# A change to a kernel

A Trainium2 kernel in Tile. Each change is traced through the code before it is run; then its result is given, and at the end why.

## The inputs

From the reference program:

~~~python
D_MODEL = 1024
BATCH = 1
SEQ = 256
DEPTH = 2
POOL_WINDOWS = (2, 4, 8, 16)
POOL_GROUP = 64
POOL_WIDTH = POOL_GROUP * len(POOL_WINDOWS)
ATTN_HEADS = 4
ATTN_HEAD_DIM = 64
ATTN_WIDTH = ATTN_HEADS * ATTN_HEAD_DIM
IDX_HEADS = 8
IDX_DIM = 64
TOPK_MAX = 256
Q_BLOCK = 128
HGRN_HEADS = 4
HGRN_EXPAND = 128
HGRN_HEAD_V = 128
HGRN_KW = HGRN_HEADS * HGRN_EXPAND
HGRN_VW = HGRN_HEADS * HGRN_HEAD_V
HGRN_CHUNK = 64
KEY_MAX = 1.0 - 1e-6
REL_BUCKETS = 32
REL_MAX_DIST = 128
D_FF = 2816
N_SUB = 3
DN_ALPHA = (2 * DEPTH) ** 0.25
DN_BETA = (8 * DEPTH) ** -0.25
LN_EPS = 1e-5
RMS_EPS = 1e-6
MIX_WIDTH = POOL_WIDTH + ATTN_WIDTH + HGRN_VW
MIX_IN_WIDTHS = (POOL_WIDTH, ATTN_WIDTH, ATTN_WIDTH, ATTN_WIDTH, IDX_HEADS * IDX_DIM, IDX_DIM, IDX_HEADS,
                 HGRN_KW, HGRN_KW, HGRN_VW, HGRN_VW, 3 * D_MODEL)
MIX_IN_WIDTH = sum(MIX_IN_WIDTHS)
MIX_SPLITS = tuple(int(s) for s in np.cumsum(MIX_IN_WIDTHS)[:-1])
GRID_W = 64
CTX_LEN = 256
N_ODD = DEPTH // 2
def setup_inputs(seed=0):
    out = dict(first_inputs(seed))
    for name, value in second_inputs(seed + 1).items():
        if name != "x":
            out[name + "_2"] = value
    return out
def setup_inputs(seed=0):
    import zlib
    import numpy as np
    out = dict(_drawn_inputs(seed))
    spreads = {}
    factors = {'b_ada': 4.404,
     'pool_scale': 8.0,
     'hgrn_lb': 8.0,
     'hgrn_norm_g': 8.0,
     'norm_ffn_g_2': 3.151,
     'ffn_conv_b_2': 7.749,
     'gla_ab_2': 8.0,
     'ml_conv_b_2': 8.0,
     'gla_norm_g_2': 7.296,
     'ml_norm_g_2': 4.635,
     'ssd_conv_b_2': 7.152,
     'ssd_d_2': 8.0,
     'ssd_norm_g_2': 3.626}
    for name, (base, spread) in spreads.items():
        noise = np.random.default_rng([zlib.crc32(name.encode()), seed]).standard_normal(out[name].shape)
        drawn = base * np.exp(spread * noise) if base else spread * noise
        out[name] = jnp.asarray(drawn.astype(out[name].dtype))
    for name, factor in factors.items():
        out[name] = (out[name] * factor).astype(out[name].dtype)
    return out
~~~

## The kernel

This version passes the check below. Parts that the changes do not touch are left out, as marked.

~~~python
import math
from contextlib import ExitStack
from itertools import chain, cycle, islice
import numpy as np
import concourse.bass as bass
import concourse.tile as tile
from concourse import mybir
from concourse._compat import with_exitstack
F32 = mybir.dt.float32
F32R = mybir.dt.float32r
U8 = mybir.dt.uint8
AF = mybir.ActivationFunctionType
OP = mybir.AluOpType
AX = mybir.AxisListType
T = 256
D = 1024
KT = 8
DFF = 2816
FT = DFF // 128
ALPHA = 4.0 ** 0.25
LEVELS = (2, 4, 8, 16, 32, 64, 128)
NEG = -3.0e38
# ... lines 23 to 29 stand in the diff
EVEN_OFF = dict(gq=0, gk=256, gv=512, gg=1024, mq=1536, mk=2048, mv=2560, mo=3072, mg=3584)
MIX_OFF = dict(a=0, q=256, k=512, v=768, qi=1024, ki=1536, wi=1600, hq=1608, hf=2120, hi=2632, hg=3144, gates=3656)
def _consts():
    u = np.arange(128)[:, None]
    t = np.arange(128)[None, :]
    f = lambda m: m.astype(np.float32)
    parts = dict(
        ident=f(u == t), flip=f(u + t == 127), off4=0.25 * f(u != t),
# ... lines 38 to 46 left out
        same = (u // L) == (t // L)
# ... lines 48 to 55 left out
    offs = {k: i * 128 for i, k in enumerate(parts)}
    both = dict(ones=np.ones((128, 128), np.float32), cf=f(u <= t), sf=f(u > t), cb=f(u >= t), sb=f(u < t))
    lev = np.concatenate(levf + levb + list(both.values()), axis=1)
    boffs = {k: 1792 + i * 128 for i, k in enumerate(both)}
# ... lines 60 to 76 left out
_COLV = (
    ("c", 8), ("c_2", 8), ("c_ctx_2", 8), ("b_ada", 144), ("ln_g", 48), ("ln_b", 48), ("mod_b_2", 96),
    ("norm_mix_g_2", 16), ("pool_scale", 4), ("ml_conv_b_2", 8), ("ffn_conv_w_2", 792), ("norm_ffn_g_2", 16), ("hgrn_norm_g", 8), ("gla_norm_g_2", 4),
# ... lines 80 to 82 left out
_COLO = {}
# ... lines 84 to 95 left out
class _K:
    def __init__(self, ctx, tc, I, out, dbg=None):
        self.ctx, self.tc, self.nc, self.I, self.out, self.dbg = ctx, tc, tc.nc, I, out, dbg or {}
        en = ctx.enter_context
        self.cp = en(tc.tile_pool(name="consts", bufs=1))
        self.wraw = en(tc.tile_pool(name="wraw", bufs=3))
        self.wsp = en(tc.tile_pool(name="wsplit", bufs=3))
        self.st = en(tc.tile_pool(name="stream", bufs=1))
        self.pp = en(tc.tile_pool(name="psum", bufs=2, space=bass.MemoryType.PSUM))
        self.dram = en(tc.tile_pool(name="scratch", bufs=1, space=bass.MemoryType.DRAM))
        self.gp = None
# ... lines 107 to 112 stand in the diff
            self.nc.gpsimd.dma_start(self.dbg[name], ap)
    def fill(self, units):
        self.credit += units
# ... lines 116 to 121 stand in the diff
    def weave(self, *gens):
        gens = [[g, n, 0] for g, n in gens]
        while gens:
            x = min(gens, key=lambda x: (x[2] + 0.5) / x[1])
            x[2] += 1
            try:
                next(x[0])
# ... lines 129 to 132 left out
    def mm(self, out, lhsT, rhs, start=True, stop=True):
        self.nc.tensor.matmul(out, lhsT, rhs, start=start, stop=stop)
    def ps(self, shape, tag="mm"):
        return self.pp.tile(shape, F32, tag=tag, name=tag, bufs=dict(mm=2, acc=3, aux=2, gv=1)[tag])
    def tt(self, out, a, b, op, eng=None):
        (eng or self.nc.vector).tensor_tensor(out=out, in0=a, in1=b, op=op)
    def mul(self, out, a, b, eng=None):
        self.tt(out, a, b, OP.mult, eng)
    def add(self, out, a, b, eng=None):
        self.tt(out, a, b, OP.add, eng)
    def sub(self, out, a, b, eng=None):
        self.tt(out, a, b, OP.subtract, eng)
    def stt(self, out, a, s, b, op0, op1, **kw):
        self.nc.vector.scalar_tensor_tensor(out, a, s, b, op0=op0, op1=op1, **kw)
    def ts(self, out, a, s1, s2=None, op0=OP.mult, op1=OP.bypass, eng=None):
        if s2 is None:
            (eng or self.nc.vector).tensor_scalar(out, a, s1, None, op0=op0)
        else:
            (eng or self.nc.vector).tensor_scalar(out, a, s1, s2, op0=op0, op1=op1)
    def act(self, out, a, f=AF.Copy, **kw):
        self.nc.scalar.activation(out, a, f, **kw)
    def silu2(self, out, p, th):
        self.act(th, p, AF.Tanh, scale=0.5)
        self.stt(out, th, 1.0, p, OP.add, OP.mult)
    def split(self, h, l, src, eng=None):
        self.act(h, src)
        self.sub(l, src, h.bitcast(F32), eng)
    def col(self, name, i, n=1):
        o = _COLO[name] + i
        return self.colv[:, o:o + n]
# ... lines 163 to 170 left out
    def rows(self, pool, src, n, tag, bufs=1):
        self.flush()
        t = pool.tile([128, n], F32, tag=tag, name=tag, bufs=bufs)
        self.nc.sync.dma_start(t, bass.AP(tensor=src.tensor, offset=src.offset, ap=[[0, 128], [1, n]]))
# ... lines 175 to 177 left out
    def setup(self):
        nc, I, cp = self.nc, self.I, self.cp
        self.small = cp.tile([128, _SMALL.shape[1]], F32, name="small")
        self.ones1 = cp.tile([128, 1], F32, name="ones1")
        nc.vector.memset(self.ones1, 1.0)
        self.ident = self.c("ident")
        self.mhalf = cp.tile([128, 8], F32, name="mhalf")
        nc.vector.memset(self.mhalf, -0.5)
        self.colv = cp.tile([128, _NCOL], F32, name="colv")
        self.cond = cp.tile([128, 24], F32, name="cond")
        with self.tc.tile_pool(name="start", bufs=4) as self.sup:
            self.mods = {(l, j): [cp.tile([128, 8], F32, name=f"m{q}{l}{j}") for q in "AB"] for l in range(2) for j in range(3)}
            self.gates = {k: self.dram.tile([1, D], F32, name=f"gate{k[0]}{k[1]}") for k in self.mods}
            loads = self.start_loads()
            next(loads)
            raw = self.sup.tile([128, 1, 128], F32, tag="vraw", name="vraw", bufs=1)
            self.vectors(0, 1, raw, [nc.scalar, nc.sync],
                         lambda: nc.scalar.dma_start(self.small[:, :128], I["c_small"][:, :128]))
# ... lines 196 to 202 stand in the diff
        raw = pool.tile([128, 16, 128], F32, tag="big", name="vraw", bufs=1)
        self.vectors(1, nb, raw, [nc.scalar])
        nc.sync.dma_start(self.small[:, 128:], I["c_small"][:, 128:])
        for n, k in (("hgrn_norm_g", 8), ("gla_norm_g_2", 4)):
            self.ts(self.col(n, 0, k), self.col(n, 0, k), 0.5)
        self.lev = cp.tile([128, _LEV.shape[1]], F32R, name="levr")
        self.mask = cp.tile([128, _MASK.shape[1]], U8, name="mask")
        for dst, src in ((self.lev, I["c_lev"]), (self.mask, I["c_mask"])):
            n = dst.shape[1]
            for o in range(0, n, 1024):
                m = min(1024, n - o)
# ... lines 214 to 228 stand in the diff
            src, o, r = self.I[name], _COLO[name], 0
            while r < size:
                b, q = divmod(o + r, 128)
                n = min(128 - q, size - r)
                m = (size - r) // 128 if n == 128 and b0 <= b else 1
                if b0 <= b < b1:
                    s = bass.AP(tensor=src.tensor, offset=src.offset + r * 128, ap=[[128, n], [128 * 128, m], [1, 128]])
                    engs[0].dma_start(raw[q:q + n, b - b0:b - b0 + m], s)
                    engs = engs[1:] + engs[:1]
                r += n * m
        if loads is not None:
            loads()
        for b in range(b0, b1, 4):
            p = self.ps([128, 512], "aux")
            n = min(512, _NCOL - b * 128, (b1 - b) * 128)
            for o in range(0, n, 128):
# ... lines 245 to 274 stand in the diff
        w = self.I["w_ada"][0]
        for h in range(2):
            for c in (1, 0):
                c0 = c * D + h * 512
                for k0 in range(0, KT, 4):
                    raw = self.sup.tile([128, 4, 512], F32, tag="sraw", name="sraw", bufs=8)
                    self.nc.sync.dma_start(raw, w[k0 * 128:(k0 + 4) * 128, c0:c0 + 512].rearrange("(a p) n -> p a n", p=128))
                    self.start += [(h, c, k0 + i, raw[:, i]) for i in range(4)]
                    yield
        self.x = self.st.tile([128, 2, D], F32, tag="r", name="r", bufs=1)
        self.nc.sync.dma_start(self.x, self.by_t(self.I["x"][0]))
    def start_mod(self, A, B):
        p = self.ps([128, 2, 8], "acc")
        for i, (h, c, k, raw) in enumerate(self.start):
            s = self.cond[:, k:k + 1]
            o = lambda j: p[:, c, h * 4 + j:h * 4 + j + 1]
            if k == 4:
                for j in range(4):
                    self.mm(o(j), raw[:, j * 128:(j + 1) * 128], s, i + j == 4, False)
            elif k == 0:
                acc = self.sup.tile([128, 512], F32, tag="sacc", name="sacc", bufs=4)
                self.act(acc, raw, AF.Copy, scale=s)
            else:
                self.stt(acc, raw, s, acc, OP.mult, OP.add)
            if k == KT - 1:
                for j in range(4):
# ... lines 301 to 325 stand in the diff
            late()
    def load(self, src, shape, prep=None):
        a, n = shape
        raw = self.wraw.tile([128, 2048], F32, tag="raw", name="raw")
        r = raw[:, :a * n].rearrange("p (a n) -> p a n", a=a)
        if prep is not None:
            prep(r)
        else:
            self.nc.sync.dma_start(r, src)
# ... lines 335 to 352 left out
    def kcols(self, w, c0, n):
        return w[:, c0:c0 + n].rearrange("(k p) n -> p k n", p=128)
    def prod_T(self, p, W, hT, ks=range(KT)):
        for k in ks:
            self.mm3(p, (W[0][:, k], W[1][:, k]), (hT.h[:, k], hT.l[:, k]), k == ks[0], k == ks[-1])
    def dense_T(self, hT, w, c0, n, evac, prep=None):
        for b in range(0, n, 256):
            m = min(256, n - b)
            r = self.load(self.kcols(w, c0 + b, m) if prep is None else None, (KT, m), prep)
# ... lines 362 to 368 left out
    def dense_rows(self, hT, w, c0, n, evac, prep=None):
        for b in range(0, n, 256):
            m = min(256, n - b)
            r = self.load(self.kcols(w, c0 + b, m) if prep is None else None, (KT, m), prep)
            ps = [self.ps([128, 256]) for _ in range(2)]
            for k0 in (0, 4):
                W = self.wsplit(r[:, k0:k0 + 4])
                for t in range(2):
                    s = slice(t * 128, t * 128 + 128)
                    for k in range(4):
                        kk = k0 + k
                        self.mm3(ps[t][:, :m], (hT.h[:, kk, s], hT.l[:, kk, s]), (W[0][:, k], W[1][:, k]),
                                 kk == 0, kk == KT - 1)
# ... lines 382 to 390 left out
        acc = {}
# ... lines 392 to 413 left out
        for k0 in range(0, KT, 2):
            p = self.ps([128, 2, T], "aux")
# ... lines 416 to 430 left out
        self.ts(out, var, eps, None, op0=OP.add)
# ... lines 432 to 434 left out
    def ffn(self, hT, w_in, w_out, post, tail, more):
        with self.tc.tile_pool(name="ffn", bufs=1) as fp:
            G = fp.tile([128, FT, T], F32R, name="gh")
            L = fp.tile([128, FT, T], F32R, name="gl")
            for j in range(0, FT, 2):
                rg = self.load(self.kcols(w_in, j * 128, 256), (KT, 256))
                ru = self.load(self.kcols(w_in, DFF + j * 128, 256), (KT, 256))
                more(fp, j)
                for i in range(2):
                    p = self.ps([128, 2, T])
                    m = slice(i * 128, i * 128 + 128)
                    for q, r in enumerate((rg, ru)):
# ... lines 447 to 450 left out
                    self.mul(g, s, p[:, 1])
                    self.split(G[:, j + i], L[:, j + i], g)
                    self.fill(2)
            self.run(self.dense_out(_Pair(G, L), FT, w_out, post()))
            tail(fp)
    def post_ln(self, i, x, Grow):
        r = self.st.tile([128, 2, D], F32, tag="r", name="r", bufs=1)
        stats = self.st.tile([128, 2, 2, 6], F32, tag="stats", name="stats", bufs=2)
        self.nc.sync.dma_start(r, x)
        G = self.rows(self.st, Grow, D, "G")
        for t in range(2):
            self.ts(r[:, t], r[:, t], ALPHA)
        def evac(h, t, acc):
            s = slice(h * 512, h * 512 + 512)
            u = self.tmp([128, 512])
            self.mul(u, acc, G[:, s])
            self.add(r[:, t, s], r[:, t, s], u)
            self.nc.vector.bn_stats(stats[:, t, h, :], r[:, t, s])
        def finish():
            mv = self.st.tile([128, 2, 4], F32, tag="mv", name="mv", bufs=2)
            for t in range(2):
                self.nc.vector.bn_aggr(mv[:, t, 0:2], stats[:, t])
                self.rstd(mv[:, t, 2:3], mv[:, t, 1:2], 1e-5)
                self.stt(mv[:, t, 3:4], mv[:, t, 0:1], -1.0, mv[:, t, 2:3], OP.mult, OP.mult)
                s = slice(0, 512)
                self.act(r[:, t, s], r[:, t, s], AF.Identity, scale=mv[:, t, 2:3], bias=mv[:, t, 3:4])
                s = slice(512, D)
                self.ts(r[:, t, s], r[:, t, s], mv[:, t, 2:3], mv[:, t, 3:4], OP.mult, OP.add)
            xn = self.dram.tile([128, 2, D], F32, name=f"xn{i}")
            def out(eng=self.nc.gpsimd):
                for h in range(2):
                    s = slice(h * 512, h * 512 + 512)
                    gb = self.st.tile([128, 2, 512], F32, tag="G", name="lngb", bufs=1)
                    for j, v in enumerate(("ln_g", "ln_b")):
                        src = self.I[v][i // 3, i % 3, s]
                        self.nc.sync.dma_start(gb[:, j], bass.AP(tensor=src.tensor, offset=src.offset, ap=[[0, 128], [1, 512]]))
                    for t in range(2):
                        self.mul(r[:, t, s], r[:, t, s], gb[:, 0], eng)
                        self.add(r[:, t, s], r[:, t, s], gb[:, 1], eng)
                        if i < 5:
                            self.nc.sync.dma_start(xn[:, t, s], r[:, t, s])
            return r, xn, out
        return evac, finish
    def first_mod(self, l, j):
# ... lines 495 to 508 stand in the diff
            self.operand(0)
            for i in range(n):
# ... lines 511 to 522 stand in the diff
            self.dump(f"x{(i - 1) // 3}{(i - 1) % 3}", x)
        st = {}
# ... lines 525 to 530 stand in the diff
            self.cur = st["f"]()
            if nxt:
                self.operand(i + 1)
            for part in PARKED[i] if i < len(PARKED) else ():
                self.run(self.park(part, pool))
        def more(pool, step):
# ... lines 537 to 552 left out
    def mix_setup(self):
        nc, I = self.nc, self.I
# ... lines 555 to 559 left out
        p = self.ps([128, 512], "aux")
        self.mm(p[:4, :384], oh[:32, 384:388], oh[:32, :384])
        row = self.tmp([128, 512])
        self.act(row[:4, :384], p[:4, :384])
        self.relrow = d = self.dram.tile([4, 384], F32, name="relrow")
        nc.sync.dma_start(d, row[:4, :384])
    def bias_setup(self):
        nc, d = self.nc, self.relrow
        hank = self.st.tile([128, 4, T], F32, tag="G", name="hank", bufs=1)
        nc.sync.dma_start(hank, bass.AP(tensor=d.tensor, offset=d.offset + 1, ap=[[1, 128], [384, 4], [1, T]]))
        for h in range(2):
            p = self.ps([128, 512], "aux")
            self.mm(p, self.c("flip"), hank[:, 2 * h:2 * h + 2].rearrange("p a b -> p (a b)"))
            self.act(self.relb[:, 2 * h:2 * h + 2].rearrange("p a b -> p (a b)"), p)
    def lower_bound(self):
        nc, I = self.nc, self.I
        e = self.st.tile([128, 2, 512], F32, tag="G", name="lbe", bufs=1)
        src = I["hgrn_lb"]
        nc.sync.dma_start(e, bass.AP(tensor=src.tensor, offset=src.offset, ap=[[0, 128], [512, 2], [1, 512]]))
# ... lines 579 to 584 left out
        self.mul(e, e, m[:, None, :].to_broadcast([128, 2, 512]))
        self.add(m, e[:, 0], e[:, 1])
        self.sub(m, m, e[:, 0])
        self.ts(self.omlb, m, -1.0, 1.0, OP.mult, OP.add)
    def mixer(self, l, hT, post, tail, more):
        I = self.I
        w = I["mix_w_in"][l]
        sgd = self.dram.tile([128, 24, T], F32, name=f"sg{l}")
        with self.tc.tile_pool(name="mix", bufs=1) as mp:
            YH = mp.tile([128, KT, T], F32R, name="yh")
            YL = mp.tile([128, KT, T], F32R, name="yl")
            with self.tc.tile_pool(name="mixin", bufs=1) as hp:
# ... lines 597 to 603 left out
            with self.tc.tile_pool(name="merge", bufs=1) as gp:
# ... lines 605 to 619 left out
        I = self.I
# ... lines 621 to 635 left out
                p2 = self.ps([128, T], "aux")
# ... lines 637 to 680 left out
            p = self.ps([128, 2, 2, 2, 64], "acc")
# ... lines 682 to 693 left out
                p = self.ps([128, 2, 128], "acc")
# ... lines 695 to 699 left out
    def hgrn_in(self, l, hT, w, hp):
        nc = self.nc
        key = hp.tile([128, 2, 512], F32, tag="key", name="hkey", bufs=1)
# ... lines 703 to 712 left out
        self.act(v, v, AF.Ln, scale=-1.0, bias=1.0)
# ... lines 714 to 720 left out
            p = self.ps([128, 2, T], "aux")
# ... lines 722 to 739 left out
                    p = self.ps([128, 512], "acc")
# ... lines 741 to 762 left out
            p = self.ps([128, 128], "acc")
            self.mm(p, Z[:, 0, 7], Z[:, 1, 7])
            self.act(S[:, 2], p)
            po = self.ps([128, 2, 128], "acc")
# ... lines 767 to 774 left out
    def head_norm(self, p, mult, eps=1e-6):
# ... lines 776 to 804 left out
        self.run(self.dense_T(hT, w, 0, 72, ev, prep=prep))
        self.run(self.dense_T(hT, w, MIX_OFF["qi"], 512, lambda i, p: self.act(qi[:, i], p)))
        p = self.ps([128, 2, 8], "aux")
# ... lines 808 to 811 left out
    def attention(self, a, hT, w, ap, YH, YL):
# ... lines 813 to 818 left out
        for t in (1, 0):
# ... lines 820 to 825 left out
                    p = self.ps([128, 2, T], "aux")
# ... lines 827 to 845 left out
            self.ts(sc[:, :n], sc[:, :n], LOWEST, None, OP.is_equal)
            self.ts(sc[:, :n], sc[:, :n], 1.0, BIG, OP.subtract, OP.mult)
# ... lines 848 to 850 left out
        yield from self.dense_T(hT, w, MIX_OFF["q"], 512, lambda i, p: self.act(qk[:, i], p))
        yield from self.dense_rows(hT, w, MIX_OFF["v"], 256, lambda b, m, t, p: self.act(v[:, t, b:b + m], p))
        for t in (1, 0):
            n = 128 * (t + 1)
            tok = slice(t * 128, t * 128 + 128)
            sc = scs[t]
            lg = ap.tile([128, 4, T], F32, tag="lg", name="lg", bufs=1)
            for a in range(2):
                p = self.ps([128, 2, T], "aux")
                for j in range(2):
                    self.mm(p[:, j, :n], q[half(a), j, tok], kk[half(a), j, :n])
                self.stt(lg[:, a:4:2, :n], p[:, :, :n], 64 ** -0.5, self.relb[:, a:4:2, T - n:], OP.mult, OP.add)
# ... lines 863 to 865 left out
            for h in range(4):
                self.act(lg[:, h, :n], lg[:, h, :n], AF.Exp, bias=mx[:, 0, h:h + 1], accum_out=mx[:, 1, h:h + 1])
            nc.vector.reciprocal(mx[:, 2], mx[:, 1])
            for h in range(4):
                self.ts(lg[:, h, :n], lg[:, h, :n], mx[:, 2, h:h + 1])
            yield
            yb = self.ps([128, 2, 128], "aux")
            for h in range(4):
                p = self.ps([128, T], "aux")
                pt = ap.tile([128, T], F32, tag="pt", name="pt", bufs=2)
                for s in range(t + 1):
                    nc.tensor.transpose(p[:, s * 128:(s + 1) * 128], lg[:, h, s * 128:(s + 1) * 128], self.ident)
# ... lines 878 to 884 left out
    def pool_mix(self, l, hT, w, ap, YH, YL):
        nc, I = self.nc, self.I
        a = ap.tile([128, 2, T], F32, name="pa")
        yield from self.dense_rows(hT, w, MIX_OFF["a"], 256, lambda b, m, t, p: self.act(a[:, t, b:b + m], p))
# ... lines 889 to 893 left out
        for j in range(2):
# ... lines 895 to 897 left out
            for g in range(2):
                o = slice(g * 64, g * 64 + 64)
                gs = slice((2 * j + g) * 64, (2 * j + g) * 64 + 64)
                self.mm(p[o, 0:128], a[:, 0, gs], band[:, 3 * g])
                self.mm(p[o, 128:T], a[:, 0, gs], band[:, 3 * g + 2], True, False)
                self.mm(p[o, 128:T], a[:, 1, gs], band[:, 3 * g + 1], False, True)
            f = self.tmp([128, T], "g")
            nc.vector.tensor_copy(f, p)
            p2 = self.ps([128, T])
            self.mm(p2, pw[:, j], f)
            f2 = self.tmp([128, T], "silu")
# ... lines 909 to 934 stand in the diff
    def square_sums(self, x):
        ss = self.st.tile([128, 2, 2], F32, tag="rss", name="rss", bufs=4)
        for t in range(2):
            for h in range(2):
                self.square_sum(x[:, t, h * 512:(h + 1) * 512], ss[:, t, h:h + 1])
        return ss
    def rms(self, ss):
# ... lines 942 to 944 left out
        self.ts(v, v, 1.0 / D, None)
        self.rstd(v, v, 1e-6)
        return v
    def rms_rows(self, x, ss, n):
        v = self.rms(ss)
        for t in range(2):
            self.act(n[:, t, :512], x[:, t, :512], AF.Copy, scale=v[:, t:t + 1])
            self.ts(n[:, t, 512:], x[:, t, 512:], v[:, t:t + 1])
    def gated(self, r, G, ss=None):
        def evac(h, t, acc):
            s = slice(h * 512, h * 512 + 512)
            u = self.tmp([128, 512])
            self.mul(u, acc, G[:, s])
# ... lines 958 to 961 left out
    def softlogs(self, zs, spaces):
        for z, a in zip(zs, spaces):
            self.stt(a, z, -1.0, z, OP.mult, OP.min)
        for a in spaces:
            self.act(a, a, AF.Exp)
        for a in spaces:
            self.act(a, a, AF.Ln, bias=1.0)
        for z, a in zip(zs, spaces):
            self.stt(z, z, 0.0, a, OP.min, OP.subtract)
    def conv3(self, p, wname, w0, stride, bname, bi, out, pool):
# ... lines 972 to 974 left out
        self.act(out, p, AF.Identity, scale=self.col(wname, w0 + stride), bias=self.col(bname, bi))
        self.act(u, p)
        self.stt(v(out)[:, :, 1:], v(u)[:, :, :T - 1], self.col(wname, w0), v(out)[:, :, 1:], OP.mult, OP.add)
        self.stt(v(out)[:, :, :T - 1], v(u)[:, :, 1:], self.col(wname, w0 + 2 * stride), v(out)[:, :, :T - 1], OP.mult, OP.add)
        self.silu2(out, out, u)
    def gla_in(self, o, hT, s, gp, ep):
        nc, I = self.nc, self.I
# ... lines 982 to 989 left out
        self.add(one, self.ident[:, 16:17], self.ident[:, 48:49])
        yield from self.dense_T(hT, w, 0, 80, lambda i, p: self.act(r1T[:80], p[:80], AF.Identity, bias=one[:80]), prep=prep)
        o["qT"] = qT = gp.tile([128, 2, T], F32, tag="gq", name="gq", bufs=1)
        o["kT"] = kT = gp.tile([128, 2, T], F32, tag="gk", name="gk", bufs=1)
        vs = self.sp.tile([128, 2, D], F32, tag="big", name="gvsil", bufs=1)
        o["v"], o["sil"] = v, sil = vs[:, :, 0:512], vs[:, :, 512:D]
# ... lines 996 to 1001 left out
        o["gates"] = gates = ep.tile([128, 2, 16], F32, tag="mgates", name="mgates", bufs=2)
        gb = self.rows(gp, I["ml_gate_b_2"][0], 16, "gateb")
        p = self.ps([128, 2, 16], "aux")
# ... lines 1005 to 1017 left out
            p = [self.ps([128, 256], "aux") for _ in range(2)]
# ... lines 1019 to 1033 left out
    def gla(self, o, s, gp, Y):
# ... lines 1035 to 1039 left out
        for j in range(2):
# ... lines 1041 to 1046 left out
            for qc, kc, d in dirs:
                Z = gp.tile([128, 2, 8, 128], F32, tag="gz", name="gz", bufs=1)
                cs = slice(d * 256 + j * 128, d * 256 + j * 128 + 128)
                for t in range(2):
                    late = t == (1 - d)
                    mm2 = lambda p, c, tt, a, b: (self.mm(p, lah[:, tt, cs], c, a, False),
                                                  self.mm(p, lal[:, tt, cs], c, False, b))
                    p = self.ps([128, 512], "acc")
                    mm2(p, self.lev[:, d * 896:d * 896 + 512], t, True, True)
                    self.act(Z[:, t, 0:4].rearrange("p a b -> p (a b)"), p, AF.Exp)
                    p = self.ps([128, 512], "acc")
# ... lines 1058 to 1060 left out
                    p = self.ps([128, 128], "acc")
# ... lines 1062 to 1087 left out
                    p = self.ps([128, 128], "acc")
# ... lines 1089 to 1093 left out
                    p = self.ps([128, 2, 128], "acc")
# ... lines 1095 to 1097 left out
                    p = self.ps([128, 256], "acc")
# ... lines 1099 to 1106 left out
                po = self.ps([128, 2, 128], "acc")
# ... lines 1108 to 1130 left out
        nc, I = self.nc, self.I
# ... lines 1132 to 1148 left out
    def mlstm(self, o, s, ep, Y, big):
        nc = self.nc
        qT, kT, v1, gates = (o[k] for k in ("mq", "mk", "v1", "gates"))
# ... lines 1152 to 1156 left out
        rows = []
        for d in range(2):
            p = self.ps([128, 2, T], "aux")
# ... lines 1160 to 1175 left out
            p = self.ps([128, 2, 3, 4], "aux")
# ... lines 1177 to 1194 left out
        for h in range(4):
# ... lines 1196 to 1203 left out
                p = self.ps([128, 2, 128], "aux")
# ... lines 1205 to 1209 left out
            for d in range(2):
                if s:
                    kw = krw[:, 1].rearrange("p (t c) -> p t c", t=2)
                    for t in range(2):
                        self.act(kw[:, t], kr[:, t], AF.Copy, scale=ecols[:, t, 1, d, h:h + 1])
                    pst = self.ps([128, 130], "aux")
# ... lines 1216 to 1219 left out
                pe = self.ps([128, 3, 128], "aux")
                bc = self.onehot[:, h:h + 1].to_broadcast([4, 128])
                far = slice(b * 128, b * 128 + 128)
                sc = self.wr("sb" if d else "sf")
                for i in range(2):
                    self.mm(pe[:, 0:2], bc, rows[d][:, i], i == 0, False)
                    self.mm(pe[:, 2], bc, rows[d][:, i, far], False, False)
# ... lines 1227 to 1229 left out
                self.act(E[:, 0:2], pe[:, 0:2], AF.Exp, bias=cols[:, a, 0, d, h:h + 1])
                self.act(E[:, 2], pe[:, 2], AF.Exp, bias=cols[:, b, 0, d, h:h + 1])
                self.mul(E[:, 0:2].rearrange("p a b -> p (a b)"), E[:, 0:2].rearrange("p a b -> p (a b)"), pq[:, a])
                self.mul(E[:, 2], E[:, 2], pq[:, b, far])
                pn = self.ps([128, 2, 130], "gv")
# ... lines 1235 to 1239 left out
                else:
                    nc.vector.tensor_copy(nd[:, :, d], pn)
                    pi = self.ps([128, 2, 130], "gv")
                    for t in range(2):
                        self.mm(pi[:, t], qT[:, h, t * 128:(t + 1) * 128], self.ml_state[:, d, h])
                    for t in range(2):
                        self.stt(nd[:, t, d], pi[:, t], ecols[:, t, 1, d, h:h + 1], nd[:, t, d], OP.mult, OP.add)
# ... lines 1247 to 1249 left out
            self.stt(den, dn, -1.0, dn, OP.mult, OP.max)
            self.tt(den, den, ecols[:, :, 0, :, h], OP.max)
            nc.vector.reciprocal(den, den)
            self.mul(nd[:, :, :, 0:128], nd[:, :, :, 0:128], den[:, :, :, None].to_broadcast([128, 2, 2, 128]))
            self.add(nd[:, :, 0, 0:128], nd[:, :, 0, 0:128], nd[:, :, 1, 0:128])
            sg = o["sig"][:, :, h * 128:h * 128 + 128]
            self.stt(sg, sg, 1.0, nd[:, :, 0, 0:128], OP.add, OP.mult)
# ... lines 1257 to 1260 left out
            self.ts(ss, ss, 1.0 / 128, None)
            self.rstd(ss, ss, 4e-6)
            self.mul(sg, sg, ss[:, :, None].to_broadcast([128, 2, 128]))
            for _ in self.rows_to_T(sg, [self.col("ml_norm_g_2", h)], lambda k: Y(4 + h), "aux"):
                pass
            yield
    def load_rows(self, pool):
        self.crows = n = pool.tile([128, 2, D], F32, tag="big", name="nc", bufs=1)
# ... lines 1269 to 1276 stand in the diff
        self.hc_park = self.dram.tile([128, KT, T], F32, name="hcp")
        self.nc.sync.dma_start(self.hc_park, f)
    def load_context(self, pool, hp):
        f = pool.tile([128, KT, T], F32, tag="big", name="hcf", bufs=1)
        self.hc = self.pair(hp, KT, T, "hc")
        self.nc.sync.dma_start(f, self.hc_park)
        for k in range(0, KT, 4):
            self.split(self.hc.h[:, k:k + 4], self.hc.l[:, k:k + 4], f[:, k:k + 4])
    def park(self, i, pool):
        w = self.I["even_w_in_2"][0]
        i, o = divmod(i, 2)
        if i + o == 0:
            self.ml_park = [self.dram.tile([128, 4, T], F32, name=f"ml{q}") for q in "qkv"]
        dst = self.ml_park[i]
        if i < 2:
            def ev(k, p):
# ... lines 1293 to 1295 left out
                if i:
                    self.ts(out, out, 128 ** -0.5 / 4)
                self.nc.sync.dma_start(dst[:, k], out)
            yield from self.dense_T(self.hc, w, EVEN_OFF["mq"] + i * 512 + o * 256, 256, ev)
        else:
# ... lines 1301 to 1304 left out
            yield from self.dense_rows(self.hc, w, EVEN_OFF["mv"] + o * 256, 256, ev)
    def even_latents(self, n):
# ... lines 1307 to 1314 left out
        self.to_T(n, *self.mods2[0, 0, 0], self.hl)
        yield
    def even(self, xc):
        nc, I = self.nc, self.I
        hc, hl = self.hc, self.hl
        with self.tc.tile_pool(name="even", bufs=1) as ep:
# ... lines 1321 to 1324 left out
            nc.vector.tensor_copy(self.onehot, self.ident[0:4, 0:4])
            self.lowest = ep.tile([128, 128], F32R, name="lowest")
            self.ts(self.lowest, self.ident, -BIG)
            c, l = {}, {}
            with self.tc.tile_pool(name="gla", bufs=1) as gp:
                n = gp.tile([128, 2, D], F32, tag="gz", name="nl", bufs=1)
# ... lines 1331 to 1336 left out
                self.run(self.gla_in(l, hl, 0, gp, ep))
# ... lines 1338 to 1357 left out
            with self.tc.tile_pool(name="late", bufs=1) as lp:
# ... lines 1359 to 1377 left out
    def conv_ffn(self, layer, ss, xc=None):
        nc, I = self.nc, self.I
        w = I["ffn_w_up_2"][layer]
        cw = lambda dy, dx, i: self.col("ffn_conv_w_2", layer * 396 + (dy * 3 + dx) * 44 + i)
        ns = 1 if xc is None else 2
        r, hT = self.r, self.hl if ns == 1 else self.hT
        out_ss = self.st.tile([128, 2, 2], F32, tag="rss", name="rss", bufs=4)
        with self.tc.tile_pool(name="cffn", bufs=1) as fp:
# ... lines 1386 to 1446 left out
        nc, I = self.nc, self.I
# ... lines 1448 to 1452 left out
        p = self.ps([128, 4, 64], "aux")
# ... lines 1454 to 1481 left out
            p2 = self.ps([128, 4, 128], "gv")
# ... lines 1483 to 1489 left out
        p = self.ps([128, 4, 128], "gv")
# ... lines 1491 to 1494 left out
    def odd_group(self, o, g, K, gp, Y, big):
# ... lines 1496 to 1523 left out
        for t in range(2):
            tok = slice(t * 128, t * 128 + 128)
            p = self.ps([128, 128], "aux")
# ... lines 1527 to 1535 left out
            for hq in range(2):
                h0 = g * 8 + hq * 4
                pe = self.ps([128, 512], "aux")
# ... lines 1539 to 1553 left out
                for a in range(4):
                    c0 = (hq * 4 + a) * 64
# ... lines 1556 to 1569 left out
            self.ts(ss, ss, 1.0 / 512, None)
            self.rstd(ss, ss, 4e-6)
            self.ts(z[:, t], z[:, t], ss)
            yield
        for _ in self.rows_to_T(z, [self.col("ssd_norm_g_2", g * 4 + k) for k in range(4)], lambda k: Y[:, g * 4 + k], "aux"):
            yield
    def odd(self):
        nc, I = self.nc, self.I
        hT = self.hT
        with self.tc.tile_pool(name="odd", bufs=1) as gp:
# ... lines 1580 to 1584 left out
            for _ in range(3):
                next(first)
# ... lines 1587 to 1591 left out
            next(first)
            K["dsk"] = self.rows(gp, I["ssd_d_2"][0], 32, "dsk")
            K["wendc"], K["wend"], K["ecum"], K["etot"] = wendc, wend, ecum, etot = (
                t_("wendc"), t_("wend"), t_("ecum"), t_("etot"))
            p = self.ps([128, 2, 64], "aux")
            q = [slice(d * 32, d * 32 + 32) for d in range(2)]
# ... lines 1598 to 1601 left out
            self.stt(wendc, wendc, 0.25, dtc, OP.mult, OP.mult)
            p = self.ps([128, 3, 2, 64], "aux")
            for d in range(2):
                for i, c in enumerate((("cf", "sf"), ("cb", "sb"))[d]):
# ... lines 1606 to 1610 left out
            self.stt(wend, wend, 0.25, dt, OP.mult, OP.mult)
            self.run(first)
# ... lines 1613 to 1618 left out
            G = self.rows(self.st, self.gates2[1, 0, 0], D, "G")
# ... lines 1620 to 1623 left out
            self.weave((self.odd_group(o, 3, K, gp, Y, "mm"), 14), (islice(out, 5), 3))
            split(12)
            self.run(out)
        return ss
    def second_block(self):
        xc = self.dram.tile([128, 2, D], F32, name="xc")
        with self.tc.tile_pool(name="second", bufs=1) as self.sp:
            with self.tc.tile_pool(name="evenT", bufs=1) as self.hp:
# ... lines 1632 to 1638 stand in the diff
                self.lo_pool = 5
                ss, css = self.even(xc)
            self.dump("s000", self.r)
            self.dump("s100", xc)
            with self.tc.tile_pool(name="restT", bufs=1) as hp:
                self.hT = self.pair(hp, KT, 2 * T, "hT")
                self.hl, self.hc = self.hT.tokens(slice(0, T)), self.hT.tokens(slice(T, 2 * T))
                self.context(xc, css, self.mods2[0, 1, 1])
                self.layers(xc, ss)
    def layers(self, xc, ss):
# ... lines 1649 to 1660 left out
        for t in range(2):
            for h in range(2):
                s = slice(h * 512, h * 512 + 512)
                self.stt(r[:, t, s], r[:, t, s], v[t], G[:, s], OP.mult, OP.mult)
                self.nc.sync.dma_start(self.by_t(self.out[0])[:, t, s], r[:, t, s])
@with_exitstack
def _body(ctx, tc, I, out, dbg=None):
    k = _K(ctx, tc, I, out, dbg)
    k.gctx = tc.tile_pool(name="gemv", bufs=2, side="right")
    k.gp = k.gctx.__enter__()
# ... lines 1671 to 1673 left out
_INS = (
    "x", "c", "w_ada", "b_ada", "ln_g", "ln_b", "ffn_w_in", "ffn_w_out", "mix_w_in", "pool_w", "pool_scale", "rel_bias",
    "hgrn_lb", "hgrn_norm_g", "w_branch", "w_out", "c_2", "ctx_2", "c_ctx_2", "mod_w_2", "mod_b_2", "norm_mix_g_2",
    "norm_ffn_g_2", "final_norm_g_2", "ffn_w_up_2", "ffn_conv_w_2", "ffn_conv_b_2", "ffn_w_down_2", "even_w_in_2",
# ... lines 1678 to 1681 left out
def kernel(**inputs):
    import concourse.bacc as _bacc
    from concourse.bass_utils import run_bass_kernel_spmd as _run
    nc = _bacc.Bacc("TRN2", target_bir_lowering=False, num_devices=1)
    arrays, I = {}, {}
# ... lines 1687 to 1689 left out
        I[name] = nc.dram_tensor(f"in_{name}_dram", a.shape, mybir.dt.from_np(a.dtype), kind="ExternalInput").ap()
    out = nc.dram_tensor("out_0_dram", (1, T, D), F32, kind="ExternalOutput").ap()
# ... lines 1692 to 1695 left out
~~~

## The check

Each version is built for the chip and then run in the instruction-level simulator with its race detector on. The run must end, and the outputs must be finite and agree with the reference within bounds. A version can fail by a data race, a semaphore race, a deadlock, NaN or inf, wrong values, a read of memory that it has not written, or a refusal by the build. The simulator fills memory that was never written with NaN and refuses most reads of bytes that still belong to an earlier tile. Tile gives a tile its slot at its first write; tiles of one tag take their slots in the order in which the code first writes them, while other ready work may be reordered; a deadlock over slots is found when the kernel is built.

## Change 1, to the kernel above

~~~diff
--- before.py
+++ after.py
@@ -23,7 +23,7 @@
 LOWEST = -3.4e38
 BIG = 1.0e30
 WINDOWS = (2, 4, 8, 16)
-PACE = (6, 6.5, 8, 7, 7.5, 6.5)
+PACE = (4.2, 10.5, 4.2, 4.2, 8, 4.2)
 LO_POOL = (4, 4, 4, 4, 4, 5)
 PARKED = ((), (0,), (1, 2), (3, 4), (5,))
 FIRST_PARKED = [bool(x) for x in PARKED].index(True)
@@ -107,6 +107,7 @@
         self.nsplit = 0.0
         self.lo_pool = 4
         self.filler, self.credit, self.pace = iter(()), 0, 6
+        self.ready = set()
         self.late = None
     def dump(self, name, ap):
         if name in self.dbg:
@@ -116,6 +117,9 @@
         while self.credit >= self.pace:
             self.credit -= self.pace
             next(self.filler, None)
+    def need(self, gen, key):
+        while key not in self.ready:
+            next(gen)
     def run(self, gen):
         for _ in gen:
             pass
@@ -196,7 +200,7 @@
             self.run(loads)
             self.act(self.cond, self.col("c", 0, 24), AF.Silu)
             self.start_mod(*self.mods[0, 0])
-        self.filler = self.all_mods()
+        self.single, self.double = self.single_mods(), self.double_mods()
     def more_setup(self, pool):
         nc, I, cp = self.nc, self.I, self.cp
         nb = -(-_NCOL // 128)
@@ -214,15 +218,12 @@
                 raw = self.gp.tile([128, 1024], F32, tag="graw", name="craw", bufs=3)
                 nc.sync.dma_start(raw[:, :m], src[:, o:o + m])
                 nc.vector.tensor_copy(dst[:, o:o + m], raw[:, :m])
-    def all_mods(self):
-        second = self.second_mods()
+    def single_mods(self):
         for k in self.mods:
-            if k == (1, 0):
-                yield from islice(second, 5)
             if k != (0, 0):
                 yield from self.first_mod(*k)
             yield from self.first_gate(*k)
-        yield from second
+        yield from self.second_single()
     def vectors(self, b0, b1, raw, engs, loads=None):
         nc = self.nc
         for name, size in _COLV:
@@ -245,30 +246,60 @@
                 m = min(128, n - o)
                 nc.tensor.transpose(p[:, o:o + m], raw[:m, b - b0 + o // 128], self.ident[:m, :m])
             nc.vector.tensor_copy(self.colv[:, b * 128:b * 128 + n], p[:, :n])
-    def gemv(self, w, c0, conds):
+    def gemv(self, w, c0, cd):
         self.flush()
-        accs = [self.gp.tile([128, 512], F32, tag=f"acc{i}", name=f"acc{i}", bufs=1) for i in range(len(conds))]
+        acc = self.gp.tile([128, D], F32, tag="acc", name="acc", bufs=1)
+        for k in range(KT):
+            raw = self.gp.tile([128, D], F32, tag="graw", name="graw", bufs=3)
+            self.nc.sync.dma_start(raw, w[k * 128:(k + 1) * 128, c0:c0 + D])
+            s = self.cond[:, cd + k:cd + k + 1]
+            if k == 0:
+                self.act(acc, raw, AF.Copy, scale=s)
+            else:
+                self.stt(acc, raw, s, acc, OP.mult, OP.add)
+            if k == 3:
+                yield
+        return acc
+    def gemv_sum(self, w, c0, cd):
+        acc = yield from self.gemv(w, c0, cd)
+        p = self.ps([128, 8], "gv")
+        for k in range(8):
+            self.mm(p[:, k:k + 1], acc[:, k * 128:(k + 1) * 128], self.ones1)
+        return p
+    def gemv_cols(self, w, c0, cd, bias, out, plus=0.0):
+        p = yield from self.gemv_sum(w, c0, cd)
+        self.stt(out, p, plus, bias, OP.add, OP.add)
+        yield
+    def gemv2(self, w, c0):
+        p = self.ps([2, 512], "gv")
+        cond = self.cond[:, 8:24].rearrange("p (s k) -> p k s", s=2)
         for k0 in range(0, KT, 2):
             raw = self.gp.tile([128, 2, 512], F32, tag="graw", name="graw", bufs=3)
             self.nc.sync.dma_start(raw, w[k0 * 128:(k0 + 2) * 128, c0:c0 + 512].rearrange("(a p) n -> p a n", p=128))
             for a in range(2):
-                k = k0 + a
-                for acc, cd in zip(accs, conds):
-                    s = self.cond[:, cd + k:cd + k + 1]
-                    if k == 0:
-                        self.act(acc, raw[:, a], AF.Copy, scale=s)
-                    else:
-                        self.stt(acc, raw[:, a], s, acc, OP.mult, OP.add)
-        return accs
-    def gemv_cols(self, w, c0, conds, bias, outs, plus=0.0):
+                self.mm(p, cond[:, k0 + a], raw[:, a], k0 + a == 0, k0 + a == KT - 1)
+        return p
+    def gemv2_cols(self, w, c0, bias, outs, plus):
         for h in range(2):
             s = slice(h * 4, h * 4 + 4)
-            accs = self.gemv(w, c0 + h * 512, conds)
-            p = self.ps([128, 2, 4], "gv")
-            for i, (acc, out) in enumerate(zip(accs, outs)):
-                for k in range(4):
-                    self.mm(p[:, i, k:k + 1], acc[:, k * 128:(k + 1) * 128], self.ones1)
-                self.stt(out[:, s], p[:, i], plus, bias[:, s], OP.add, OP.add)
+            p = self.gemv2(w, c0 + h * 512)
+            row = self.gp.tile([2, 512], F32, tag="grow", name="grow", bufs=1)
+            self.act(row, p)
+            q = self.ps([128, 4, 2], "gv")
+            for k in range(4):
+                self.nc.tensor.transpose(q[:, k], row[:, k * 128:(k + 1) * 128], self.ident[:2, :2])
+            for i, out in enumerate(outs):
+                self.stt(out[:, s], q[:, :, i], plus, bias[:, s], OP.add, OP.add)
+            yield
+    def gemv2_rows(self, w, c0, bias, out):
+        for h in range(2):
+            s = slice(h * 512, h * 512 + 512)
+            row = self.gp.tile([2, 512], F32, tag="grow", name="grow", bufs=1)
+            src = bias[s]
+            self.nc.sync.dma_start(row, bass.AP(tensor=src.tensor, offset=src.offset, ap=[[0, 2], [1, 512]]))
+            p = self.gemv2(w, c0 + h * 512)
+            self.add(row, p, row)
+            self.nc.sync.dma_start(out[:, s], row)
             yield
     def start_loads(self):
         self.start = []
@@ -301,25 +332,18 @@
                     self.mm(o(j), acc[:, j * 128:(j + 1) * 128], self.ones1, False, i == len(self.start) - 1 and j == 3)
         for c, out, plus in ((1, A, 1.0), (0, B, 0.0)):
             self.stt(out, p[:, c], plus, self.col("b_ada", c * 8, 8), OP.add, OP.add)
-    def gemv_rows(self, w, c0, conds, bias, out, scale=1.0, plus=0.0):
-        n = len(conds)
-        for h in range(2):
-            accs = self.gemv(w, c0 + h * 512, conds)
-            p = self.ps([128, 2, 4], "gv")
-            u = self.gp.tile([128, 2, 4], F32, tag="gu", name="gu", bufs=2)
-            for i, acc in enumerate(accs):
-                for k in range(4):
-                    self.mm(p[:, i, k:k + 1], acc[:, k * 128:(k + 1) * 128], self.ones1)
-                self.stt(u[:, i], p[:, i], plus, bias[:, h * 4:h * 4 + 4], OP.add, OP.add)
-            def rest(h=h, u=u):
-                q = self.ps([8, 128], "gv")
-                r = self.gp.tile([8, 128], F32, tag="gr", name="gr", bufs=2)
-                self.nc.tensor.transpose(q[:4 * n], u.rearrange("p i k -> p (i k)")[:, :4 * n], self.ident)
-                self.ts(r[:4 * n], q[:4 * n], scale)
-                for i in range(n):
-                    self.nc.sync.dma_start(out[i, h * 512:h * 512 + 512].rearrange("(k p) -> k p", p=128), r[4 * i:4 * i + 4])
-            self.late = rest
-            yield
+    def gemv_rows(self, w, c0, cd, bias, out, scale=1.0, plus=0.0):
+        p = yield from self.gemv_sum(w, c0, cd)
+        u = self.gp.tile([128, 8], F32, tag="gu", name="gu", bufs=2)
+        self.stt(u, p, plus, bias, OP.add, OP.add)
+        def rest():
+            q = self.ps([8, 128], "gv")
+            r = self.gp.tile([8, 128], F32, tag="gr", name="gr", bufs=1)
+            self.nc.tensor.transpose(q, u, self.ident)
+            self.ts(r, q, scale)
+            self.nc.sync.dma_start(out[0].rearrange("(k p) -> k p", p=128), r)
+        self.late = rest
+        yield
     def flush(self):
         late, self.late = self.late, None
         if late is not None:
@@ -495,14 +519,16 @@
         A, B = self.mods[l, j]
         w, i = self.I["w_ada"][l], l * 3 + j
         for c, out, plus in ((1, A, 1.0), (0, B, 0.0)):
-            yield from self.gemv_cols(w, (j * 3 + c) * D, [0], self.col("b_ada", l * 72 + (j * 3 + c) * 8, 8), [out], plus)
+            yield from self.gemv_cols(w, (j * 3 + c) * D, 0, self.col("b_ada", l * 72 + (j * 3 + c) * 8, 8), out, plus)
         u = self.gp.tile([128, 8], F32, tag="mu", name="mu", bufs=1)
         self.mul(u, A, self.col("ln_b", i * 8 - 8, 8))
         self.add(B, B, u)
         self.mul(A, A, self.col("ln_g", i * 8 - 8, 8))
+        self.ready.add(("mod", l, j))
     def first_gate(self, l, j):
         c = (j * 3 + 2) * D
-        yield from self.gemv_rows(self.I["w_ada"][l], c, [0], self.col("b_ada", l * 72 + (j * 3 + 2) * 8, 8), self.gates[l, j], 0.5, 1.0)
+        yield from self.gemv_rows(self.I["w_ada"][l], c, 0, self.col("b_ada", l * 72 + (j * 3 + 2) * 8, 8), self.gates[l, j], 0.5, 1.0)
+        self.ready.add(("gate", l, j))
     def first_block(self, n):
         self.cur = (self.x, self.by_t(self.I["x"][0]), None)
         with self.tc.tile_pool(name="first", bufs=1) as self.fbp:
@@ -511,12 +537,14 @@
                 self.sub_block(i, self.hT, i + 1 < n)
     def operand(self, i, hT=None):
         self.hT = self.pair(self.fbp, KT, T, "hT") if hT is None else hT
+        if i:
+            self.need(self.single, ("mod", *divmod(i, 3)))
         self.to_T(self.cur[0], *self.mods[divmod(i, 3)], self.hT)
     def sub_block(self, i, hT, nxt, before=None):
         I = self.I
         l, j = divmod(i, 3)
         self.lo_pool = LO_POOL[i]
-        self.pace = PACE[i]
+        self.pace, self.filler = PACE[i], self.double if j == 1 else self.single
         n, x, out = self.cur
         if i:
             out()
@@ -525,6 +553,7 @@
         def post():
             if before is not None:
                 before()
+            self.need(self.single, ("gate", l, j))
             evac, st["f"] = self.post_ln(i, x, self.gates[l, j][0])
             return evac
         def tail(pool):
@@ -909,26 +938,37 @@
             self.ts(f2, p2, self.col("pool_scale", l * 2 + j))
             self.split(YH[:, j], YL[:, j], f2)
             yield
-    def second_mods(self):
-        I = self.I
+    def double_mods(self):
         self.mods2, self.gates2 = {}, {}
-        for layer in range(2):
-            w = I["mod_w_2"][layer]
-            for j, (c, g) in enumerate(((0, "norm_mix_g_2"), (3, "norm_ffn_g_2"))):
-                ns = 1 if layer and j else 2
-                M = self.cp.tile([128, 2, 2, 8], F32, name=f"mod2{layer}{j}")
-                for q, cc, plus in ((0, c + 1, 1.0), (1, c, 0.0)):
-                    yield from self.gemv_cols(w, cc * D, [8, 16][:ns], self.col("mod_b_2", layer * 48 + cc * 8, 8),
-                                              [M[:, s, q] for s in range(ns)], plus)
-                for s in range(ns):
-                    self.mul(M[:, s, 0], M[:, s, 0], self.col(g, layer * 8, 8))
-                    self.mods2[layer, j, s] = (M[:, s, 0], M[:, s, 1])
-                cc = c + 2
-                ns = 1 if layer else 2
-                rows = self.dram.tile([ns, D], F32, name=f"gates2{layer}{j}")
-                for s in range(ns):
+        for layer, j in ((0, 0), (0, 1), (1, 0)):
+            w, b = self.I["mod_w_2"][layer], self.I["mod_b_2"][layer]
+            M = self.cp.tile([128, 2, 2, 8], F32, name=f"mod2{layer}{j}")
+            for q, cc, plus in ((0, j * 3 + 1, 1.0), (1, j * 3, 0.0)):
+                yield from self.gemv2_cols(w, cc * D, self.col("mod_b_2", layer * 48 + cc * 8, 8), [M[:, s, q] for s in range(2)], plus)
+            for s in range(2):
+                self.mul(M[:, s, 0], M[:, s, 0], self.col(("norm_mix_g_2", "norm_ffn_g_2")[j], layer * 8, 8))
+                self.mods2[layer, j, s] = (M[:, s, 0], M[:, s, 1])
+            self.ready.add(("mod2", layer, j))
+            if layer == 0:
+                cc = j * 3 + 2
+                rows = self.dram.tile([2, D], F32, name=f"gates2{layer}{j}")
+                for s in range(2):
                     self.gates2[layer, j, s] = rows[s]
-                yield from self.gemv_rows(w, cc * D, [8, 16][:ns], self.col("mod_b_2", layer * 48 + cc * 8, 8), rows)
+                yield from self.gemv2_rows(w, cc * D, b[cc * D:cc * D + D], rows)
+    def second_single(self):
+        w = self.I["mod_w_2"][1]
+        col = lambda cc: self.col("mod_b_2", 48 + cc * 8, 8)
+        M = self.cp.tile([128, 2, 8], F32, name="mod211")
+        def gate(j):
+            rows = self.dram.tile([1, D], F32, name=f"gates21{j}")
+            self.gates2[1, j, 0] = rows[0]
+            return self.gemv_rows(w, (j * 3 + 2) * D, 8, col(j * 3 + 2), rows)
+        yield from gate(0)
+        for q, cc, plus in ((0, 4, 1.0), (1, 3, 0.0)):
+            yield from self.gemv_cols(w, cc * D, 8, col(cc), M[:, q], plus)
+        self.mul(M[:, 0], M[:, 0], self.col("norm_ffn_g_2", 8, 8))
+        self.mods2[1, 1, 0] = (M[:, 0], M[:, 1])
+        yield from gate(1)
     def square_sum(self, x, ss):
         junk = self.tmp([128, x.shape[-1]])
         self.act(junk, x, AF.Square, accum_out=ss)
@@ -1269,8 +1309,7 @@
         self.nc.sync.dma_start(n, self.by_t(self.I["ctx_2"][0]))
         self.rms_rows(n, self.square_sums(n), n)
     def even_context(self, pool):
-        while (0, 0, 1) not in getattr(self, "mods2", ()):
-            next(self.filler)
+        self.need(self.double, ("mod2", 0, 0))
         f = pool.tile([128, KT, T], F32, tag="hcf", name="hcf", bufs=1)
         self.hc = self.pair(pool, KT, T, "hc")
         self.to_T(self.crows, *self.mods2[0, 0, 1], self.hc, f)
@@ -1632,7 +1671,8 @@
                 self.hl = self.pair(self.hp, KT, T, "hl")
                 self.operand(5, self.hl)
                 self.sub_block(5, self.hl, False, lambda: self.load_context(self.sp, self.hp))
-                self.run(self.filler)
+                self.run(self.single)
+                self.run(self.double)
                 self.flush()
                 self.gctx.__exit__(None, None, None)
                 self.r = self.cur[0]
~~~

### Trace

**Step 1. Hunks in order.**
- `PACE`: six new values.
- `self.ready` set and `need(gen, key)`: host-side control only.
- `setup`: one filler becomes two generators, `self.single` and `self.double`.
- `single_mods` replaces `all_mods` and ends in `second_single()`.
- `gemv`: one accumulator, `acc` [128, 1024], bufs=1; `graw` tiles [128, 1024]; a yield at `k == 3`.
- `gemv_sum`, `gemv_cols`: PSUM `gv` [128, 8], eight one-column matmuls.
- `gemv2`, `gemv2_cols`, `gemv2_rows`: PSUM `gv` [2, 512], then [128, 4, 2]; SBUF `grow` [2, 512], bufs=1.
- `gemv_rows`: `gu` [128, 8], `gr` bufs 2 to 1.
- `first_mod`, `first_gate`: new arguments and `ready.add`.
- `operand`, `post`, `sub_block`, `even_context`: `need` calls and the filler choice.
- `double_mods`, `second_single`: the old `second_mods` divided in two.
- `second_block` runs both generators, then flushes and closes the pool.

**Step 2. `gemv` across its yield.** For k=0 the ScalarE line `self.act(acc, raw, AF.Copy, scale=s)` writes all 1024 columns. For k=1 to 7 `stt` accumulates in place. With three `graw` slots, k=3 waits for k=0's tile, whose one reader is that `act`. The yield leaves `acc` live. Could the other generator claim that slot while it is held? `double_mods` reaches only `gemv2`, which has no `acc` tile. The next `acc` belongs to `single` itself, after the eight matmuls of the previous one have been written. A single slot suffices.

**Step 3. `gemv_sum`.** `p[:, k:k+1]` receives `acc[:, k*128:(k+1)*128].T @ ones1`: K=128, M=128, N=1. Eight starts share one bank. The Trainium skill's PSUM page says a start clears written-bits over the bank and not data, so columns 0 to 6 survive the later starts; nothing accumulates onto them. Column k holds features `c0 + k*128 + partition`, the layout of `col(..., 8)`. `p` is allocated after the yield, so `gv` is not held across it.

**Step 4. `gemv2` operands.** `self.cond[:, 8:24]` viewed as `p k s` is [128, 8, 2]; index k0+a gives [128, 2] with a step of 8, holding `c_2` and `c_ctx_2` for chunk k. With `raw[:, a]` [128, 512] the output is [2, 512], 2048 bytes, exactly one bank. Starts: `k0 + a == 0` only; stop at 7. There is no yield inside, and `p` holds the only `gv` slot, so no other group opens in that bank. All operands are F32 in SBUF and partitions agree.

**Step 5. `gemv2_cols`.** `act(row, p)` empties the bank, then `q` takes the only `gv` slot. Does `q` wait on something behind it? Its transpose needs `row`, made by the last reader of `p`; both precede it, so there is no cycle. `row[:, k*128:(k+1)*128]` is [2, 128], identity [2, 2], output `q[:, k]` [128, 2] in F32. Then `q[:, :, i]` is [128, 4] with step 2, added to `bias[:, s]` and written to `out[:, s]`; h=0 fills columns 0 to 3, h=1 columns 4 to 7. Only one VectorE input is PSUM. The mapping is right.

**Step 6. `gemv2_rows`.** DMA brings the bias to both partitions through `[[0, 2], [1, 512]]`, `self.add(row, p, row)` adds the PSUM row, and a DMA stores `out[:, s]` of the [2, D] tile. With `grow` bufs=1, the second half's bias load needs the first store finished; that store is written earlier. The waits point backward. The old path had scale 1 and plus 0 here, so values agree. `b` slices one layer's bias as a flat row, consistent with 96 columns = 2 × 6 × 1024 / 128.

**Step 7. Late gate rows.** `rest` transposes `u` [128, 8] to [8, 128]; `out[0]` viewed `(k p)` is [8, 128]. Can a gate be read before `rest` is issued? `ready.add(("gate", ...))` runs on resumption after the last yield, then the next `gemv` begins with `self.flush()`. Besides, `post_ln` calls `self.rows`, which flushes before its DMA. The store thus precedes the read in the code; with `gr` at one buffer, the next `ts` merely waits for the previous store.

**Step 8. `need` termination.** `single_mods` visits (0,0) to (1,2); gates are added for all six, mods for all but (0,0). `operand` guards with `if i:`, so (0,0) is never awaited. `("mod2", 0, 0)` is added after both `mods2[0, 0, s]` are set. No awaited key lacks its `add`, and the printed callers are not inside the generator they advance.

**Step 9. `self.gates2` and `self.mods2`.** `double_mods` creates the dictionaries on its first `next`; `second_single` writes them. Might `single` arrive first? It needs 6 gates × 2 plus 5 mods × 4 = 32 yields before that. Block 0 alone would have to supply about 134 credits at pace 4.2; its printed `fill(2)` calls give 44. Block 1 then sets the filler to `double`, and `even_context` also drives it. The remaining fill calls are left out, so this margin is not exact. Keys later read, (1,0,0) gates and (0,1,1) mods among them, are all written.

**Step 10. Faster pace against `more_setup`.** `first_mod(0,1)` reads `ln_b`, past column 128, on the seventh `next`. That was at 42 credits and is now at 29.4, around `j=14` of the feed-forward loop. `more_setup` loads those columns; the step at which it is called is left out. `more(fp, j)` precedes the fills in each trip, so a call at any `j` up to 14 is early enough. Open, but no printed line places it later.

**Step 11. Space and pool end.** Two 2 KiB accumulators become one of 4 KiB, `grow` adds 2 KiB, `gr` gives back 512 bytes: about 1.5 KiB more, while `mod211` is smaller than its predecessor. The total cannot be formed. `run(single)`, `run(double)`, `flush()` precede `gctx.__exit__`, so no tile outlives the pool.

**Step 12. Weighing.** No certain fault appears. The riskiest new access is the gate row read in `post_ln`, closed by `need` together with the flush in `rows`. Residual doubts are the unseen call point of `more_setup`, unseen fill counts and the small space growth. The forecast is that the version should pass.

Verdict before the run: it passes the check (chance of passing: 82 in 100).

### Result

The version passed the check. It also gave the right result on a Trainium2 chip.

## Why change 1 passed

A near version deadlocked:

~~~text
DeadlockException: Deadlock detected!
Tile gv_5835 (needed by I-5836, InstMatmult from kernel.py::138) is waiting for a slot of tag 'gv' (without tag= or offset=, a tile's tag is its name) of pool 'psum' (bufs=1); all of that tag's slots are held by gv_5577.
Tile acc_5975 (needed by I-5978, InstActivation from kernel.py::157) is waiting for a slot of tag 'acc' (without tag= or offset=, a tile's tag is its name) of pool 'gemv' (bufs=1); all of that tag's slots are held by acc_2404.
[cut]
~~~

From that version to this one:

~~~diff
--- before.py
+++ after.py
@@ -24,5 +24,5 @@
 BIG = 1.0e30
 WINDOWS = (2, 4, 8, 16)
-PACE = (4.2, 5.4, 4.2, 4.2, 4, 4.2)
+PACE = (4.2, 10.5, 4.2, 4.2, 8, 4.2)
 LO_POOL = (4, 4, 4, 4, 4, 5)
 PARKED = ((), (0,), (1, 2), (3, 4), (5,))
@@ -279,11 +279,9 @@
             for a in range(2):
                 self.mm(p, cond[:, k0 + a], raw[:, a], k0 + a == 0, k0 + a == KT - 1)
-            if k0 == 2:
-                yield
         return p
     def gemv2_cols(self, w, c0, bias, outs, plus):
         for h in range(2):
             s = slice(h * 4, h * 4 + 4)
-            p = yield from self.gemv2(w, c0 + h * 512)
+            p = self.gemv2(w, c0 + h * 512)
             row = self.gp.tile([2, 512], F32, tag="grow", name="grow", bufs=1)
             self.act(row, p)
@@ -300,5 +298,5 @@
             src = bias[s]
             self.nc.sync.dma_start(row, bass.AP(tensor=src.tensor, offset=src.offset, ap=[[0, 2], [1, 512]]))
-            p = yield from self.gemv2(w, c0 + h * 512)
+            p = self.gemv2(w, c0 + h * 512)
             self.add(row, p, row)
             self.nc.sync.dma_start(out[:, s], row)
~~~

The easiest place to break is the `gv` tag: `bufs=dict(mm=2, acc=3, aux=2, gv=1)[tag]` gives it one slot, and `single` and `double` both use it. In the passing version `gemv2` is a plain function. Its eight matmuls run without a yield and its callers read `p` before their own `yield`. `gemv_sum` takes `p` only after `yield from self.gemv(...)`. So neither `single` nor `double` is suspended while holding `gv`.

The near version had `if k0 == 2: yield` inside `gemv2`, which left `p` half accumulated. The message says gv_5835, needed by the matmul I-5836, waits for the slot held by gv_5577, and acc_5975 waits for acc_2404.

Likely reading, as the message names only the lines inside the helpers `mm` and `act`, not their callers: gv_5577 is the suspended `gemv2` tile and gv_5835 the `gemv_sum` tile of `single`. The matmuls that free acc_2404 write gv_5835, while those that finish gv_5577 stand later in the code, and their `graw` tiles come behind those read into acc_5975, which waits for acc_2404. `gemv` keeps its yield in both versions; holding `acc` alone is harmless because only `single` uses it.

The rule comes from the message and the code: a tile of a one-slot tag must not stay open across a yield if another generator can claim that tag meanwhile and the work that closes the tile waits, through data or the slot order of another shared tag such as `graw`, for work behind that claim. The changed `PACE` values likely only offset the fewer yields.

The trace in hindsight. Steps 3 and 4 decided it: "`gv` is not held across it" and "There is no yield inside". The near version's deadlock shows what the second prevents. The recount agrees: 6 × 2 + 5 × 4 = 32 yields, 32 × 4.2 = 134.4 credits, 11 × 2 × 2 = 44, and 7 × 4.2 = 29.4, reached at the fifteenth fill, `j=14`. Step 12 ranked the gate-row read as riskiest, though the one-slot `gv` tag was the place that a near version broke. Steps 9 and 10 rested on left-out fill counts and on the unseen call of `more_setup`; step 11 formed no total. The pass settles these doubts for this build.

To carry over. When generators that are advanced in turn share a one-slot tile tag, check at each `yield` whether a tile of that tag still awaits writes or its last read, and whether another generator can claim the tag meanwhile.
